# A change to a kernel

A Trainium2 kernel in raw Bass. Each change is traced through the code before it is run; then its result is given, and at the end why.

## The inputs

From the reference program:

~~~python
D_MODEL = 1024
BATCH = 1
SEQ = 2048
DEPTH = 1
DN_HEADS = 4
DN_HEAD_DIM = 128
DN_WIDTH = DN_HEADS * DN_HEAD_DIM
DN_CONV = 5
DN_CHUNK = 64
N_DIR = 2
SWA_Q_HEADS = 8
SWA_KV_HEADS = 2
SWA_HEAD_DIM = 64
SWA_WIDTH = SWA_Q_HEADS * SWA_HEAD_DIM
SWA_KV_WIDTH = SWA_KV_HEADS * SWA_HEAD_DIM
WINDOW = 128
BLOCK = 128
ROPE_THETA = 10000.0
EPS = 1e-6
MIX_WIDTH = DN_WIDTH + SWA_WIDTH
SPLITS = (DN_WIDTH, DN_WIDTH, DN_WIDTH, DN_WIDTH, N_DIR * DN_HEADS, N_DIR * DN_HEADS,
          SWA_WIDTH, SWA_KV_WIDTH, SWA_KV_WIDTH, SWA_WIDTH)
IN_WIDTH = 4 * DN_WIDTH + 2 * N_DIR * DN_HEADS + 2 * SWA_WIDTH + 2 * SWA_KV_WIDTH
CHUNK = 64
N_LEFT_CHUNKS = 8
BAND = (N_LEFT_CHUNKS + 1) * CHUNK
ATT_HEADS = 8
ATT_HEAD_DIM = 64
D_ATT = ATT_HEADS * ATT_HEAD_DIM
D_CONV = D_MODEL // 2
CONV_WIDTH = 3
MAX_REL = 128
N_REL = 2 * MAX_REL + 1
NEG_BIG = -1e30
IN_SIZES = (D_ATT, D_ATT, D_ATT, D_ATT, D_CONV, D_CONV, D_CONV, D_CONV, D_MODEL, D_MODEL)
IN_COLS = sum(IN_SIZES)
def setup_inputs(seed=0):
    out = dict(first_inputs(seed))
    for name, value in second_inputs(seed + 1).items():
        if name != "x":
            out[name + "_2"] = value
    return out
def setup_inputs(seed=0):
    import zlib
    import numpy as np
    out = dict(_drawn_inputs(seed))
    spreads = {}
    factors = {'norm_w': 3.812,
     'dn_out_norm_w': 19.309,
     'swa_q_norm_w': 8.0,
     'swa_k_norm_w': 8.0,
     'swa_sinks': 8.0,
     'rel_bias_2': 64.0,
     'conv_b_2': 64.0,
     'norm_g_2': 8.0,
     'w_att_out_2': 5.694}
    for name, (base, spread) in spreads.items():
        noise = np.random.default_rng([zlib.crc32(name.encode()), seed]).standard_normal(out[name].shape)
        drawn = base * np.exp(spread * noise) if base else spread * noise
        out[name] = __import__('jax').numpy.asarray(drawn.astype(out[name].dtype))
    for name, factor in factors.items():
        out[name] = (out[name] * factor).astype(out[name].dtype)
    return out
~~~

## The kernel

This version passes the check below. Parts that the changes do not touch are left out, as marked.

~~~python
from contextlib import ExitStack
import numpy as np
import concourse.bass as bass
from concourse import mybir
F32 = mybir.dt.float32
F32R = mybir.dt.float32r
I32 = mybir.dt.int32
ALU = mybir.AluOpType
ACT = mybir.ActivationFunctionType
AX_X = mybir.AxisListType.X
P = 128
SEQ = 2048
# ... lines 13 to 21 left out
DN_TILES = 3 * DN_W // P
GATES = 8
ROW_COLS = 784
ROW_GROUP = ROW_COLS // 2
BETA_AT = 0
SWQ_AT = 16
SWV_AT = SWQ_AT + 640
SW_HEADS = 8
HD = 64
C_ID, C_TRIF, C_TRIB, C_ONES, C_MINF, C_MINB, C_MAXF, C_MAXB = range(8)
C_BAND = 8
N_CONST = 11
# ... lines 34 to 58 stand in the diff
        return [self.sem(f"{name}{i}") for i in range(n)]
def split_products(nc, out, parts, first=True, last=True):
    n = len(parts)
    for i, (ah, al, bh, bl) in enumerate(parts):
        nc.tensor.matmul(out, ah, bh, start=(first and i == 0), stop=False)
        nc.tensor.matmul(out, ah, bl, start=False, stop=False)
        mm = nc.tensor.matmul(out, al, bh, start=False, stop=(last and i == n - 1))
    return mm
def of_pair(j, t):
    return 2 * j + t, t % 2, j + t // 2
def tile_pairs(eng, step, peel=1):
    H = TILES // 2
    with eng.Fori(0, H - peel) as j:
        for t in range(2):
            step(j, t, 2 * peel + 1 - t)
    for j in range(H - peel, H):
# ... lines 75 to 81 stand in the diff
        wrow = c.sb("wrow", [P, DM])
        ident = c.sb("ident", [P, P])
        stat = [c.sb(f"stat{s}", [P, 4, 2]) for s in range(2)]
        pt = [c.ps(f"pt{s}", [P, DM]) for s in S]
        w_in = c.sem("w_in")
        const_in = c.sem("const_in")
        x_in = c.sems("x_in", 4)
        sumsq = c.sems("sumsq", 2)
        var_ready = c.sems("var_ready", 2)
        rms_ready = c.sems("rms_ready", 2)
        rstd_ready = c.sems("rstd_ready", 2)
        xs_ready = c.sems("xs_ready", 4)
# ... lines 94 to 100 stand in the diff
            with eng.Fori(0, N - 1) as j:
                for p in range(2):
                    step(j, p, True)
            for p in range(2):
                step(N - 1, p, p == 0)
        def slots(j, p):
            return [(2 * (p % 2) + e, j + p // 2, j * (4 * P) + (2 * p + e) * P) for e in range(2)]
        @block.sync
        def _(sp):
            for s in S:
                sp.dma_start(xb[s][:], x[s]).then_inc(x_in[s], 16)
                if s == 1:
# ... lines 113 to 120 left out
        def _(act):
# ... lines 122 to 130 left out
            def step(j, p, more):
                if more:
                    roots(j, p + 1)
                for s, u, at in slots(j, p):
                    act.wait_ge(turned[s], u + 1 + START)
                    nc.scalar.copy(hi[:, :, bass.ds(at, P)], pt[s][:].rearrange("p (k t) -> p k t", k=KT)).then_inc(
# ... lines 137 to 139 left out
        def _(dve):
# ... lines 141 to 152 left out
            def step(j, p, more):
                if more:
                    norms(j, p + 1)
                for s, u, at in slots(j, p):
                    dve.wait_ge(hi_ready[s], u + 1 + START)
                    nc.vector.tensor_tensor(lo[:, :, bass.ds(at, P)], pt[s][:].rearrange("p (k t) -> p k t", k=KT),
                                            hi[:, :, bass.ds(at, P)].bitcast(F32), ALU.subtract).then_inc(
# ... lines 160 to 172 left out
                    mm.then_inc(turned[s], 1)
def weight_tiles(c):
    raw = [c.sb(f"wraw{s}", [P, KT, P]) for s in range(2)]
    whi = [c.sb(f"whi{s}", [P, KT, P], F32R) for s in range(2)]
    wlo = [c.sb(f"wlo{s}", [P, KT, P], F32R) for s in range(2)]
    return raw, whi, wlo
def feature_tile(nc, out, whi, wlo, hi, lo):
    for g in range(GROUPS):
        at = slice(g * NCOL, (g + 1) * NCOL)
        mm = split_products(nc, out[:, at], [(whi[:, k, :], wlo[:, k, :], hi[:, k, at], lo[:, k, at])
                                             for k in range(KT)])
    return mm
# ... lines 185 to 191 stand in the diff
        acc = [c.sb(f"acc{s}", [P, SEQ]) for s in range(2)]
        pp = [c.ps(f"pp{s}", [P, SEQ]) for s in range(2)]
        taps_in = c.sem("taps_in")
        w_in = c.sems("w_in", 2)
        hi_ready = c.sems("hi_ready", 2)
        lo_ready = c.sems("lo_ready", 2)
        product = c.sems("product", 2)
        copied = c.sems("copied", 2)
        edges = c.sem("edges")
        tap_done = c.sems("tap_done", 2)
        silu_done = c.sems("silu_done", 2)
        stored = c.sems("stored", 2)
        piece_product = c.sems("piece_product", GROUPS)
# ... lines 205 to 211 stand in the diff
        @block.sync
        def _(sp):
            def load(n):
                s = n % 2
                if n >= 2:
                    sp.wait_ge(lo_ready[s], n // 2 + START)
                sp.dma_start(raw[s][:], w_tiles[n]).then_inc(w_in[s], 16)
            load(0)
            load(1)
            sp.dma_start(taps[:], conv_w.rearrange("n p t -> p n t")).then_inc(taps_in, 16)
            load(2)
            for n in range(LAST):
# ... lines 224 to 298 left out
                pe.wait_ge(copied[s], n // 2 + START)
                feature_tile(nc, pp[s], whi[s], wlo[s], hi, lo).then_inc(product[s], 1)
            s = LAST % 2
            pe.wait_ge(lo_ready[s], LAST // 2 + 1 + START)
            pe.wait_ge(copied[s], LAST // 2 + START)
            for g, at in enumerate(cols):
                split_products(nc, pp[s][:, at], [(whi[s][:, k, :], wlo[s][:, k, :], hi[:, k, at], lo[:, k, at])
                                                  for k in range(KT)]).then_inc(piece_product[g], 1)
def rows_prepare(nc, w_groups, hi, lo, rows, consts, qkv, pack):
    WR = ROW_GROUP
    NG = 2
# ... lines 310 to 316 stand in the diff
        wlo = c.sb("wlo", [P, KT, WR], F32R)
        ob = [c.sb(f"ob{s}", [P, WR]) for s in S]
        ident = c.sb("ident", [P, P])
        tri = c.sb("tri", [P, 2, P])
        fm = [c.sb(f"fm{s}", [P, 3, 2, P]) for s in range(3)]
        sq = c.sb("sq", [P, 4, P])
        norm = c.sb("norm", [P, 4, 4])
        q_tok = c.sb("q_tok", [P, C2])
        out = [c.sb(f"out{s}", [P, 7, C2]) for s in S]
        pp = [c.ps(f"pp{s}", [P, NCOL]) for s in S]
        qk_p = [c.ps(f"qk_p{s}", [P, 4, P]) for s in S]
# ... lines 328 to 341 left out
        v_copied = c.sem("v_copied")
        summed = c.sem("summed")
        eps_added = c.sem("eps_added")
        rooted = c.sem("rooted")
        inverted = c.sem("inverted")
        scale_ready = c.sem("scale_ready")
        normed = c.sems("normed", 2)
        fm_turned = c.sem("fm_turned")
        fm_copied = c.sem("fm_copied")
        gram_done = c.sem("gram_done")
        kk_copied = c.sem("kk_copied")
# ... lines 353 to 359 stand in the diff
        @block.sync
        def _(sp):
            def load_w(n):
                s = n % 2
                if n >= 2:
                    sp.wait_ge(lo_ready[s], n // 2 + START)
                sp.dma_start(raw[s][:], w_groups[n // 4][:, pieces(n % 4), :]).then_inc(w_in[s], 16)
            def load_fm(v):
                i, h = divmod(v, 2)
                if v >= 3:
                    sp.wait_ge(tok_turned, v - 2 + START)
# ... lines 371 to 421 left out
        def _(pe):
# ... lines 423 to 442 left out
            def unit(u, part):
# ... lines 444 to 448 left out
                for a in range(2 * part, 2 * part + 2):
                    if t == 0:
                        pe.wait_ge(lo_ready[a % 2], 2 * g + a // 2 + 1 + START)
                    mm = split_products(nc, pp[s][:, 0:WR], [(hi[:, k, at], lo[:, k, at], whi[:, k, :], wlo[:, k, :])
                                                             for k in range(2 * a, 2 * a + 2)],
                                        first=(a == 0), last=(a == 3))
# ... lines 455 to 555 left out
                if v + 1 < HALVES:
                    front(v + 1)
                dve.wait_ge(gram_done, v + 1 + START)
                dve.wait_ge(gram_stored[s], 32 * (v // 2) + START)
                for d in S:
                    ins = nc.vector.tensor_tensor(out[s][:, 5 * (1 - d), :].rearrange("p (h t) -> p h t", h=2),
                                                  kq_p[:, 0:2, :],
                                                  tri[:, d, :].unsqueeze(1).to_broadcast([P, 2, P]), ALU.mult)
                ins.then_inc(kq_masked, 1)
GA, GB = 2, 4
G_CUM, G_NBETA = range(GA)
G_BETA, G_EREST, G_NBETAE, G_ETOT = range(GB)
# ... lines 568 to 574 stand in the diff
        ob = [c.sb(f"ob{s}", [P, WIDTH]) for s in range(2)]
        logits = c.sb("logits", [P, TILES, 2 * GATES])
        tri = c.sb("tri", [P, 3, P])
        bias = c.sb("bias", [P, GATES])
        alog = c.sb("alog", [P, GATES])
        rate = c.sb("rate", [P, GATES])
        x = c.sb("x", [P, TILES, GATES])
        low = c.sb("low", [P, TILES, GATES])
        e = c.sb("e", [P, TILES, GATES])
        ln = c.sb("ln", [P, TILES, GATES])
        beta = c.sb("beta", [P, TILES, GATES])
        g = c.sb("g", [P, TILES, GATES])
# ... lines 587 to 602 left out
        negated = c.sem("negated")
        low_ready = c.sem("low_ready")
        exp_ready = c.sem("exp_ready")
        one_added = c.sem("one_added")
        log_ready = c.sem("log_ready")
        soft_ready = c.sem("soft_ready")
        rated = c.sem("rated")
        decay_ready = c.sem("decay_ready")
        summed = c.sem("summed")
        cum_ready = c.sem("cum_ready")
        rest_ready = c.sem("rest_ready")
        ecum_ready = c.sem("ecum_ready")
# ... lines 615 to 621 stand in the diff
        def _(sp):
            def store(t):
                sp.wait_ge(copied[t % 2], t // 2 + 1 + START)
                sp.dma_start(out[t], ob[t % 2][:]).then_inc(stored[t % 2], 16)
            for a, ks in enumerate(pieces):
                sp.dma_start(raw[:, ks, :], w_group[:, ks, :]).then_inc(w_in[a], 16)
            sp.dma_start(logits[:], rows[:, :, BETA_AT:BETA_AT + 2 * GATES].rearrange("t p c -> p t c")).then_inc(
                loaded, 16)
            sp.dma_start(tri[:, 0:2, :], consts[:, C_TRIF * P:(C_TRIB + 1) * P].rearrange(
                "p (a b) -> p a b", a=2)).then_inc(loaded, 16)
            sp.dma_start(tri[:, 2, :], consts[:, C_ONES * P:(C_ONES + 1) * P]).then_inc(loaded, 16)
            sp.dma_start(bias[:], dt_bias.to_broadcast([P, GATES])).then_inc(loaded, 16)
# ... lines 634 to 715 left out
        def _(pe):
            for t in range(TILES):
# ... lines 718 to 727 left out
                for a, ks in enumerate(pieces):
                    if t == 0:
                        pe.wait_ge(lo_ready[a], 1 + START)
                    mm = split_products(nc, pp[s][:], [(hi[:, k, at], lo[:, k, at], whi[:, k, :], wlo[:, k, :])
                                                       for k in range(ks.start, ks.stop)], first=(a == 0), last=(a == 3))
                mm.then_inc(product[s], 1)
def delta_scan(nc, consts, z_masks, t1_masks, pack, gates, o):
    W = DN_W
    NL = len(LEVELS) - 2
    HP = P // 2
    QP = P // 4
    D = range(2)
# ... lines 740 to 746 stand in the diff
        tmask = c.sb("tmask", [P, 2, QP], I32)
        kk = [c.sb(f"kk{d}", [P, W]) for d in D]
        ga = [c.sb(f"ga{d}", [P, GA, 4]) for d in D]
        pk = [[c.sb(f"pk{d}{b}", [P, 2, 5, W // 2]) for b in B] for d in D]
        gb = [[c.sb(f"gb{d}{b}", [P, GB, 4]) for b in B] for d in D]
        dec = [c.sb(f"dec{d}", [P, 4, P]) for d in D]
        erow = [[c.sb(f"erow{d}{b}", [P, W]) for b in B] for d in D]
        neg_m = [[c.sb(f"neg_m{d}{b}", [P, 4, P]) for b in B] for d in D]
        a_t = [[c.sb(f"a_t{d}{b}", [P, 4, P]) for b in B] for d in D]
        kdec = [[c.sb(f"kdec{d}{b}", [P, 4, P]) for b in B] for d in D]
        qg = [[c.sb(f"qg{d}{b}", [P, 4, P]) for b in B] for d in D]
        vb = [c.sb(f"vb{d}", [P, 4, P]) for d in D]
# ... lines 759 to 788 left out
        x_done = c.sems("x_done", 2)
        x_copied = c.sems("x_copied", 2)
        uf_copied = c.sems("uf_copied", 2)
        v_gated = c.sems("v_gated", 2)
        gated = c.sems("gated", 2)
        a_ready = c.sems("a_ready", 2)
        ks_done = c.sems("ks_done", 2)
        vd_done = c.sems("vd_done", 2)
        vnew_done = c.sems("vnew_done", 2)
        vnew_copied = c.sems("vnew_copied", 2)
        o_done = c.sems("o_done", 2)
        o_copied = c.sems("o_copied", 2)
# ... lines 801 to 807 stand in the diff
        def heads(ap):
            return ap.rearrange("p (h t) -> p h t", h=4)
        def pairs(ap):
            return ap.rearrange("p (c e) t -> p c e t", c=2)
        def packed_heads(d, b, name):
            return pk[d][b][:, :, part(d, name), :].rearrange("p c (e t) -> p c e t", e=2)
        def gate(ap):
            return ap.rearrange("p (c e) -> p c e", c=2).unsqueeze(3).to_broadcast([P, 2, 2, P])
        def half(ap, b, odd):
            return ap.rearrange("p h (a two b) -> p h a two b", two=2, b=b)[:, :, :, odd, :]
        def packed(ap, b):
            return ap.rearrange("p (h a b) -> p h a b", h=4, b=b)
# ... lines 820 to 1258 left out
                    level_u(0, n, d)
            for d in D:
                last_y(0, 0, d)
            for d in D:
                last_x(0, d)
            for d in D:
                turn_u1(1, d)
            steps(step)
def gates_rope(nc, w_tiles, hi, lo, gate_out, consts, rows, norm_row, cos, sin, out):
    NH = 10
    W = NH * HD
    HH = HD // 2
# ... lines 1271 to 1277 stand in the diff
        wlo = [c.sb(f"wlo{s}", [P, KT, P], F32R) for s in S]
        ob = [c.sb(f"ob{s}", [P, NCOL]) for s in S]
        ident = c.sb("ident", [P, P])
        wrow = c.sb("wrow", [P, 2, HD])
        x = [c.sb(f"x{s}", [P, NH, HD]) for s in range(4)]
        tab = [c.sb(f"tab{s}", [P, 2, 2, HD]) for s in S]
        cw = [c.sb(f"cw{s}", [P, 2, 2, HD]) for s in S]
        sw = [c.sb(f"sw{s}", [P, 2, 2, HD]) for s in S]
        sq = c.sb("sq", [P, NH, HD])
        st = [c.sb(f"st{s}", [P, 4, 2, NH]) for s in S]
        xc = c.sb("xc", [P, NH, HD])
        xr = [c.sb(f"xr{s}", [P, NH, HD]) for s in S]
# ... lines 1290 to 1301 left out
        tab_in = c.sems("tab_in", 2)
        cos_ready = c.sems("cos_ready", 2)
        sin_ready = c.sems("sin_ready", 2)
        squared = c.sems("squared", 2)
        summed = c.sems("summed", 2)
        eps_added = c.sems("eps_added", 2)
        rooted = c.sems("rooted", 2)
        inverted = c.sems("inverted", 2)
        cosed = c.sems("cosed", 2)
        sined = c.sems("sined", 2)
        added = c.sems("added", 2)
        scaled = c.sems("scaled", 2)
# ... lines 1314 to 1320 stand in the diff
            def load_x(t):
                if t >= 4:
                    sp.wait_ge(cosed[t % 2], (t - 4) // 2 + 1 + START)
                    sp.wait_ge(sined[t % 2], (t - 4) // 2 + 1 + START)
                sp.dma_start(x[t % 4][:], rows[t, :, SWQ_AT:SWQ_AT + W].rearrange("p (h d) -> p h d", h=NH)).then_inc(
                    x_in[t % 4], 16)
            def load_tables(p):
                s = p % 2
                if p >= 2:
                    sp.wait_ge(cos_ready[s], p // 2 + START)
                    sp.wait_ge(sin_ready[s], p // 2 + START)
                at = slice(2 * p, 2 * p + 2)
# ... lines 1333 to 1542 left out
                unit(2 * p)
                if p > 0:
                    turn(2 * p - 1)
                unit(2 * p + 1)
                turn(2 * p)
            turn(TILES - 1)
def attention(nc, name, consts, load_tile, n_kt, bias_of, bias_shape, load_bias, sink_rows, lanes, shapes, span, out,
              ahead_load=None, gate_fm=None):
    key_tile, value_at = lanes
    nq, nk_tiles, vw = shapes
    first, end, ahead = span
    scale = float(HD) ** -0.5
# ... lines 1555 to 1561 stand in the diff
        qr = c.sb("qr", [P, nq, SEQ])
        kr = c.sb("kr", [P, nk_tiles, SEQ])
        vr = c.sb("vr", [P, TILES, vw])
        q = [c.sb(f"q{s}", [P, nq, P]) for s in S]
        k = [c.sb(f"k{s}", [P, nk_tiles, n_kt * P]) for s in S]
        v = [c.sb(f"v{s}", [P, n_kt, vw]) for s in S]
        neg = [c.sb(f"neg{g}", [P, n_kt * P]) for g in G]
        pr = [[c.sb(f"pr{r}{g}", [P, n_kt * P]) for g in G] for r in S]
        prt = [[c.sb(f"prt{r}{g}", [P, n_kt * P]) for g in G] for r in S]
        nmx = [c.sb(f"nmx{s}", [P, 8]) for s in S]
        den = [c.sb(f"den{s}", [P, 4, 8]) for s in S]
        rden = [c.sb(f"rden{half}", [P, 2, P]) for half in S]
# ... lines 1574 to 1591 left out
        turned = c.sems("turned", 2)
        pt_copied = c.sems("pt_copied", 2)
        weighed = c.sems("weighed", 2)
        sink_diff = c.sems("sink_diff", 2)
        sink_exp = c.sems("sink_exp", 2)
        den_sum = c.sems("den_sum", 2)
        inverted = c.sems("inverted", 2)
        den_inv = c.sems("den_inv", 2)
        spread_done = c.sems("spread_done", 2)
        rd_copied = c.sems("rd_copied", 2)
        normed = c.sems("normed", 2)
        half_done = c.sems("half_done", 2)
# ... lines 1604 to 1614 stand in the diff
                eng.wait_ge(sem, count + START)
        def fixed(t):
            lo = max(0, t + ahead + 1 - n_kt)
            n = min(TILES, t + ahead + 1) - lo
            return t, t // 2, t % 2, lo, n, (n_kt - (t + ahead + 1 - lo)) * P
        def in_loop(j, t):
            return 2 * j + t, j + t // 2, t % 2, 2 * j + (t + ahead + 1 - n_kt), n_kt, 0
        def program(eng, tile, flush=None):
            for t in range(first):
                tile(fixed(t - 1) if t else None, fixed(t), fixed(t + 1))
            with eng.Fori(0, (end - first) // 2) as j:
                for t in (first, first + 1):
# ... lines 1627 to 1634 left out
        def _(sp):
            load_tile(sp, 0, qr, kr, vr, tile_in)
            sp.dma_start(ident[:], consts[:, C_ID * P:(C_ID + 1) * P]).then_inc(const_in, 16)
            for part in range(bias_parts):
                load_bias(sp, bias, part).then_inc(bias_in[part], 16)
# ... lines 1640 to 1656 left out
        def _(pool):
            def tile(before, now, after):
# ... lines 1659 to 1663 left out
                nc.gpsimd.tensor_copy(q[s][:], qr[:, :, bass.ds(t * P, P)]).then_inc(qv_staged[s], 1)
                nc.gpsimd.tensor_copy(v[s][:, 0:n, :], vr[:, bass.ds(lo, n), :]).then_inc(qv_staged[s], 1)
            program(pool, tile)
        @block.tensor
        def _(pe):
# ... lines 1669 to 1729 left out
            def flush(last):
                behind(last, None, 0)
                values(last, PAIRS - 1)
                spread(last, 1)
            program(pe, tile, flush)
        @block.vector
        def _(dve):
            def stage_k(now, a):
# ... lines 1738 to 1740 left out
                nc.vector.tensor_copy(k[s][:, a, 0:n * P], kr[:, a, bass.ds(lo * P, n * P)]).then_inc(k_staged[s], 1)
# ... lines 1742 to 1779 left out
            def tile(before, now, after):
                t, u, s, lo, n, b0 = now
                for m in range(PAIRS):
                    if before is None and not sinks:
                        dve.wait_ge(bias_in[m], 16 + START)
# ... lines 1785 to 1811 left out
            def flush(last):
                finish(last, 0)
                denominators(last, 1)
                finish(last, 1)
            for a in range(nk_tiles):
                stage_k(fixed(0), a)
            if sinks:
# ... lines 1819 to 1821 left out
                dve.wait_ge(bias_in[0], 16 + START)
            program(dve, tile, flush)
        @block.scalar
        def _(act):
# ... lines 1826 to 1851 left out
            def store(now):
                t, u, s, lo, n, b0 = now
                act.wait_ge(normed[s], u + 1 + START)
                act.dma_start(out[:, :, bass.ds(t * P, P)].rearrange("m p t -> p m t"), ob[s][:]).then_inc(
                    stored[s], 16)
            def tile(before, now, after):
                for m in range(PAIRS):
# ... lines 1859 to 1863 left out
                    for g in G:
# ... lines 1865 to 1867 left out
                        if m == 0 and g == 0 and gb is not None:
                            t, u, s = now[0:3]
                            act.dma_start(gb[s][:], gate_fm[:, :, bass.ds(t * P, P)].rearrange("m p t -> p m t")).then_inc(
# ... lines 1871 to 1874 left out
                            sink_exponent(now, 0)
                    if m == 3 and before:
                        store(before)
            def flush(last):
                copy_spread(last, 0)
                for g in G:
                    copy_turned(last, PAIRS - 1, g)
                if sinks:
                    sink_exponent(last, 1)
                copy_spread(last, 1)
                store(last)
# ... lines 1886 to 1892 stand in the diff
        whi = c.sb("whi", [P, KT, DM], F32R)
        wlo = c.sb("wlo", [P, KT, DM], F32R)
        of = [c.sb(f"of{s}", [P, 2, W]) for s in S]
        mix = [c.sb(f"mix{s}", [P, W]) for s in S]
        gate = [c.sb(f"gate{s}", [P, W]) for s in S]
        sw = [c.sb(f"sw{s}", [P, 4, P]) for s in S]
        gsw = [c.sb(f"gsw{s}", [P, 4, P]) for s in S]
        xin = [c.sb(f"xin{s}", [P, DM]) for s in S]
        sq = c.sb("sq", [P, W])
        st = [c.sb(f"st{s}", [P, 4, 4]) for s in S]
        mhi = [c.sb(f"mhi{s}", [P, KT, P], F32R) for s in S]
        mlo = [c.sb(f"mlo{s}", [P, KT, P], F32R) for s in S]
        pt = [c.ps(f"pt{s}", [P, W]) for s in S]
        pp = [c.ps(f"pp{s}", [P, DM]) for s in S]
        const_in = c.sem("const_in")
        names = ("rows_in x_in summed2 squared summed eps_added rooted inverted normed weighted gated sw_gated turned hi_ready lo_ready product added stored").split()
# ... lines 1909 to 1915 stand in the diff
            for d in range(2):
                eng.dma_start(of[s][:, d, :], delta_o[d, i]).then_inc(m["rows_in"][s], 16)
            eng.dma_start(gate[s][:], gate_rows[i]).then_inc(m["rows_in"][s], 16)
            at = bass.ds(i * P, P)
            eng.dma_start(sw[s][:], sw_fm[:, :, at].rearrange("m p t -> p m t")).then_inc(m["rows_in"][s], 16)
            eng.dma_start(gsw[s][:], gate_fm[:, :, at].rearrange("m p t -> p m t")).then_inc(m["rows_in"][s], 16)
        def load_x(sp, j, t):
            i, s, u = of_pair(j, t)
            sp.dma_start(xin[s][:], x[i]).then_inc(m["x_in"][s], 16)
        @block.sync
        def _(sp):
# ... lines 1927 to 2052 left out
                    mm = split_products(nc, pp[s][:, a:a + NCOL],
                                        [(mhi[s][:, k, :], mlo[s][:, k, :], whi[:, k, a:a + NCOL],
                                          wlo[:, k, a:a + NCOL]) for k in range(KT)])
                mm.then_inc(m["product"][s], 1)
            pe.wait_ge(const_in, 32 + START)
            turn(0, 0)
            for a in range(4):
                pe.wait_ge(wlo_ready[a], 1 + START)
            tile_pairs(pe, step)
N_COMB = 7
A11, A12, A22, S1, S3, S2, S4 = range(N_COMB)
HALF = SEQ // 2
# ... lines 2065 to 2071 stand in the diff
        wrow = c.sb("wrow", [P, DM])
        ident = c.sb("ident", [P, P])
        stat = [c.sb(f"stat{s}", [P, 4, 2]) for s in S]
        cb = [c.sb(f"cb{s}", [P, N_COMB, K4W, P]) for s in S]
        pt = [c.ps(f"pt{s}", [P, KT, P]) for s in range(4)]
        w_in = c.sem("w_in")
        const_in = c.sem("const_in")
        x_in = c.sems("x_in", 4)
        sumsq = c.sems("sumsq", 2)
        var_ready = c.sems("var_ready", 2)
        rms_ready = c.sems("rms_ready", 2)
        rstd_ready = c.sems("rstd_ready", 2)
        xs_ready = c.sems("xs_ready", 4)
        turned = c.sems("turned", 4)
        top_ready = c.sems("top_ready", 2)
        a22_ready = c.sems("a22_ready", 2)
        s1_ready = c.sems("s1_ready", 2)
        low_ready = c.sems("low_ready", 2)
        s2_ready = c.sems("s2_ready", 2)
        s4_ready = c.sems("s4_ready", 2)
        top_hi = c.sem("top_hi")
        low_hi = c.sem("low_hi")
        mid_hi = c.sem("mid_hi")
        low_lo = c.sem("low_lo")
        top_lo = c.sem("top_lo")
# ... lines 2097 to 2103 stand in the diff
            return (TILES // 2) * (1 - n % 2) + 4 * e + n // 2
        def place(n):
            return n // 2
        @block.sync
        def _(sp):
            def load(n):
                for e in S:
                    s = 2 * (n % 2) + e
                    if n >= 2:
                        sp.wait_ge(xs_ready[s], n // 2 + START)
                    sp.dma_start(xb[s][:], x[tile(n, e)]).then_inc(x_in[s], 16)
# ... lines 2115 to 2250 left out
def project_second(nc, w_tiles, conv_w, consts, chi, clo, later, raw, qk, v_rows, z, yconv, sig):
    KINDS = second_units()
    NU = len(KINDS)
    UNITS = [(R, j, KINDS[j]) for R in range(2) for j in range(NU)]
    N = len(UNITS)
    PAD = 2
    PLAIN = {"qk": (qk, 0), "z": (z, 6), "sig": (sig, 16)}
    ROWS_OF = (1, 0, 0, 1)
    COLS_OF = (1, 0, 1, 0)
    def kind(u):
        return UNITS[u][2] if 0 <= u < N else None
    def count(kinds, u):
        return sum(1 for w in range(u) if kind(w) in kinds)
    def plain(u):
# ... lines 2265 to 2271 stand in the diff
        whi = [c.sb(f"whi{i}", [P, K4W, P], F32R) for i in range(STEPS)]
        wlo = [c.sb(f"wlo{i}", [P, K4W, P], F32R) for i in range(STEPS)]
        a_raw = [c.sb(f"araw{s}", [P, 2, K4W, P]) for s in range(3)]
        p1 = c.sb("p1", [P, NCOL])
        u2 = c.sb("u2", [P, NCOL])
        u3 = c.sb("u3", [P, NCOL])
        ob = [c.sb(f"ob{s}", [P, 2, NCOL]) for s in S]
        gu = c.sb("gu", [P, HALF + PAD])
        acc = c.sb("acc", [P, HALF])
        carry = c.sb("carry", [P, 4, PAD])
        cw = c.sb("cw", [P, 4, 4])
        ident = c.sb("ident", [P, P])
# ... lines 2284 to 2298 left out
        u2_added = c.sem("u2_added")
        u3_added = c.sem("u3_added")
        u4_added = c.sem("u4_added")
        added = c.sems("added", 4)
        shaped = c.sems("shaped", 4)
        stored = c.sems("stored", 4)
        v_turned = c.sems("v_turned", 2)
        v_copied = c.sems("v_copied", 2)
        v_stored = c.sem("v_stored")
        edge = c.sem("edge")
        gated = c.sem("gated")
        conv_done = c.sem("conv_done")
# ... lines 2311 to 2317 stand in the diff
            return pp[(STEPS * u + i) % BANKS]
        def out_block(b):
            return ob[COLS_OF[b]][:, ROWS_OF[b], :]
        def block_free(eng, b, u):
            before = kind(u - 1)
            if before in PLAIN:
                eng.wait_ge(stored[b], 16 * plain(u) + START)
            elif before == "v":
                eng.wait_ge(v_turned[b % 2], 2 * count(("v",), u) - (1 if b < 2 else 0) + START)
            elif before == "gate":
                eng.wait_ge(gated, count(("gate",), u) + START)
            elif before == "mix":
                eng.wait_ge(y_done, count(("mix",), u) + START)
        @block.sync
        def _(sp):
# ... lines 2333 to 2383 left out
            for u in range(N):
                last = u == NU - 1
# ... lines 2386 to 2394 left out
                if last:
# ... lines 2396 to 2401 left out
                if last:
# ... lines 2403 to 2405 left out
                if last:
# ... lines 2407 to 2409 left out
                if last:
# ... lines 2411 to 2413 left out
                if last:
# ... lines 2415 to 2622 left out
        def _(pe):
# ... lines 2624 to 2640 left out
            for u in range(N):
# ... lines 2642 to 2650 left out
                if u > 0:
                    turn_v(C12, u - 1)
                    turn_v(C21, u - 1)
                pe.wait_ge(u4_added, u + START)
                step(u, T3)
                pe.wait_ge(added[C11], u + START)
                step(u, T1)
                pe.wait_ge(added[C12], u + START)
                step(u, B21)
                pe.wait_ge(added[C21], u + START)
                step(u, B22)
                pe.wait_ge(p1_copied, u + 1 + START)
# ... lines 2663 to 2669 stand in the diff
        alo = c.sb("alo", [P, K4, SEQ], F32R)
        chi = c.sb("chi", [P, K4, SEQ], F32R)
        clo = c.sb("clo", [P, K4, SEQ], F32R)
        raw = c.sb("raw", [P, 2 * K4, P])
        whi = [c.sb(f"whi{s}", [P, 2 * K4, P], F32R) for s in S]
        wlo = [c.sb(f"wlo{s}", [P, 2 * K4, P], F32R) for s in S]
        sg = c.sb("sg", [P, 2, SEQ])
        ya = c.sb("ya", [P, SEQ])
        yb = c.sb("yb", [P, SEQ])
        pa = c.ps("pa", [P, SEQ])
        pc = c.ps("pc", [P, SEQ])
        a_in = c.sems("a_in", GROUPS)
        c_in = c.sems("c_in", GROUPS)
        a_hi = c.sem("a_hi")
        a_lo = c.sem("a_lo")
        c_hi = c.sem("c_hi")
        c_lo = c.sem("c_lo")
        w_in = c.sem("w_in")
        w_hi = c.sem("w_hi")
        w_lo = c.sem("w_lo")
        sig_in = c.sem("sig_in")
        prod_a = c.sem("prod_a")
        prod_c = c.sem("prod_c")
        a_done = c.sem("a_done")
# ... lines 2694 to 2700 stand in the diff
            sp.dma_start(raw[:, 0:K4, :], w_att[i]).then_inc(w_in, 16)
            sp.dma_start(raw[:, K4:2 * K4, :], w_conv[i]).then_inc(w_in, 16)
        def load_sig(sp, i):
            sp.dma_start(sg[:, 0, :], sig[i]).then_inc(sig_in, 16)
            sp.dma_start(sg[:, 1, :], sig[i + KT]).then_inc(sig_in, 16)
        @block.sync
        def _(sp):
            def next_w(i):
                sp.wait_ge(w_lo, i + 1 + START)
                sp.wait_ge(c_lo, GROUPS + START)
                load_w(sp, i + 1)
            def step(i, more):
# ... lines 2713 to 2750 left out
        def _(dve):
# ... lines 2752 to 2754 left out
            def step(i, s, more):
# ... lines 2756 to 2762 left out
                nc.vector.tensor_tensor(yb[:], pc[:], sg[:, 1, :], ALU.mult).then_inc(c_done, 1)
# ... lines 2764 to 2779 left out
        def _(pe):
# ... lines 2781 to 2783 left out
            def emit(i, s):
                pe.wait_ge(w_lo, i + 1 + START)
                for out_ps, h, l, k0, done, free in ((pa, ahi, alo, 0, prod_a, a_done), (pc, chi, clo, K4, prod_c, c_done)):
                    pe.wait_ge(free, i + START)
                    for g in G:
                        mm = chain(out_ps, s, h, l, k0, g)
                    mm.then_inc(done, 1)
            pe.wait_ge(w_lo, 1 + START)
            for g in G:
                pe.wait_ge(c_lo, g + 1 + START)
                last_c = chain(pc, 0, chi, clo, K4, g)
                pe.wait_ge(a_lo, g + 1 + START)
                last_a = chain(pa, 0, ahi, alo, 0, g)
            last_c.then_inc(prod_c, 1)
            last_a.then_inc(prod_a, 1)
            emit(1, 1)
            with pe.Fori(1, KT // 2) as j:
# ... lines 2801 to 2807 stand in the diff
        whi = c.sb("whi", [P, KT, DM], F32R)
        wlo = c.sb("wlo", [P, KT, DM], F32R)
        mt = [c.sb(f"mt{s}", [P, KT, P]) for s in S]
        mhi = [c.sb(f"mhi{s}", [P, KT, P], F32R) for s in S]
        mlo = [c.sb(f"mlo{s}", [P, KT, P], F32R) for s in S]
        xin = [c.sb(f"xin{s}", [P, DM]) for s in S]
        total = [c.sb(f"total{s}", [P, DM]) for s in S]
        y = [c.sb(f"y{s}", [P, DM]) for s in S]
        st = [c.sb(f"st{s}", [P, 4]) for s in S]
        pp = [c.ps(f"pp{s}", [P, DM]) for s in S]
        const_in = c.sem("const_in")
        w_in = c.sems("w_in", 4)
        names = ("m_in x_in hi_ready lo_ready product added squared eps_added rooted inverted normed stored").split()
# ... lines 2821 to 2827 stand in the diff
            sp.dma_start(mt[s][:], m_fm[:, :, bass.ds(j * (2 * P) + t * P, P)].rearrange("k p t -> p k t")).then_inc(
                m["m_in"][s], 16)
        def load_x(sp, j, t):
            i, s, u = of_pair(j, t)
            sp.dma_start(xin[s][:], x[i]).then_inc(m["x_in"][s], 16)
        @block.sync
        def _(sp):
            def step(j, t, follow):
                i, s, u = of_pair(j, t)
                if follow > 1:
                    sp.wait_ge(m["lo_ready"][s], u + 1 + START)
                    sp.wait_ge(const_in, 16 + START)
# ... lines 2840 to 2911 left out
        def _(pe):
# ... lines 2913 to 2922 left out
            for a in range(4):
                pe.wait_ge(wlo_ready[a], 1 + START)
                for b in (0, NCOL):
                    mm = split_products(nc, pp[0][:, b:b + NCOL],
                                        [(mhi[0][:, k, :], mlo[0][:, k, :], whi[:, k, b:b + NCOL],
                                          wlo[:, k, b:b + NCOL]) for k in range(a * KT // 4, (a + 1) * KT // 4)],
                                        first=(a == 0), last=(a == 3))
# ... lines 2930 to 2934 left out
def build(nc, d, out, scratch, stage=lambda name: True):
# ... lines 2936 to 2968 left out
    if stage("dense2"):
        with nc.sbuf_tensor("h2_hi", [P, N_COMB, 4, K4W, P], F32R) as chi, \
                nc.sbuf_tensor("h2_lo", [P, N_COMB, 4, K4W, P], F32R) as clo, \
                nc.sbuf_tensor("w2_raw", [P, 2, 2, K4W, P], F32) as w_raw:
            quads = [[w_raw[:, r, q] for q in range(2)] for r in range(2)]
            norm_combine(nc, "n2", x1, d["norm_g"], d["consts"], chi, clo, h_later, d["w_second"], quads)
            project_second(nc, d["w_second"], d["conv2"], d["consts"], chi, clo, h_later, quads, qk_fm, v_rows, z_fm,
                           yconv_fm, sig_fm)
    if stage("ca"):
        chunk_attention(nc, d, qk_fm, v_rows, z_fm, att_fm)
    if stage("merge"):
# ... lines 2980 to 2985 stand in the diff
        sp.dma_start(qr[:, :, at], qk_fm[0:4, :, at].rearrange("m p t -> p m t")).then_inc(sem, 16)
        sp.dma_start(kr[:, :, at], qk_fm[4:8, :, at].rearrange("m p t -> p m t")).then_inc(sem, 16)
        sp.dma_start(vr[:, bass.ds(t, 1), :], v_rows[t].unsqueeze(1)).then_inc(sem, 16)
    load_tile.n_dma = 3
    attention(nc, "ca", d["consts"], load_tile, 5, lambda bias, h: bias[:, h, :], [P, 8, 5 * P],
              lambda sp, bias, m: sp.dma_start(bias[:, 2 * m:2 * m + 2, :], d["rel_bias"][:, 2 * m:2 * m + 2, :]), None,
              (lambda m: m, lambda m, g: HD * (2 * m + g)), (4, 4, 512), (5, TILES - 1, 0), out,
              gate_fm=z_fm)
def window_attention(nc, d, rope_fm, rows, out, ahead_load):
    def load_tile(sp, t, qr, kr, vr, sem):
        at = bass.ds(t * P, P)
        sp.dma_start(qr[:, :, at], rope_fm[t, :, 0:4, :]).then_inc(sem, 16)
        sp.dma_start(kr[:, :, at], rope_fm[t, :, 4:5, :]).then_inc(sem, 16)
        sp.dma_start(vr[:, bass.ds(t, 1), :], rows[t, :, SWV_AT:SWV_AT + P].unsqueeze(1)).then_inc(sem, 16)
# ... lines 3000 to 3004 left out
def host_layout(inputs):
# ... lines 3006 to 3036 left out
    return {
# ... lines 3038 to 3066 left out
        "z_masks": np.stack(z_masks, axis=1).astype(np.int32),
        "t1_masks": np.stack(t1_masks, axis=1).astype(np.int32),
# ... lines 3069 to 3082 left out
~~~

## The check

Each version is built for the chip and then run in the instruction-level simulator with its race detector on. The run must end, and the outputs must be finite and agree with the reference within bounds. A version can fail by a data race, a semaphore race, a deadlock, NaN or inf, wrong values, a read of memory that it has not written, or a refusal by the build. The simulator fills memory that was never written with NaN and refuses most reads of bytes that still belong to an earlier tile.

## Change 1, to the kernel above

~~~diff
--- before.py
+++ after.py
@@ -34,25 +34,30 @@
 LEVELS = (1, 2, 4, 8, 16, 32, 64)
 HUGE = 3e38
 START = 1
+USED = []
 class Ctx:
-    def __init__(self, nc, name):
-        self.nc, self.name, self.stack, self.used = nc, name, ExitStack(), []
+    def __init__(self, nc, name, last):
+        self.nc, self.name, self.stack, self.used, self.last = nc, name, ExitStack(), [], last
     def __enter__(self):
         self.stack.__enter__()
         return self
     def __exit__(self, *e):
         r = self.stack.__exit__(*e)
         if e[0] is None:
-            self.nc.clear_and_free_semaphores(self.used)
-            self.nc.all_engine_barrier()
+            self.last.extend(self.used)
         return r
+    def open_block(self):
+        if self.last:
+            self.nc.clear_and_free_semaphores(self.last)
+            self.last.clear()
+        return self.stack.enter_context(self.nc.Block())
     def sb(self, name, shape, dt=F32):
         return self.stack.enter_context(self.nc.sbuf_tensor(f"{self.name}_{name}", shape, dt))
     def ps(self, name, shape):
         return self.stack.enter_context(self.nc.psum_tensor(f"{self.name}_{name}", shape, F32))
     def sem(self, name):
         self.used.append(self.nc.alloc_semaphore(f"{self.name}_{name}"))
-        engines = (self.nc.gpsimd, self.nc.scalar, self.nc.vector, self.nc.tensor, self.nc.sync)
+        engines = (self.nc.gpsimd, self.nc.scalar, self.nc.vector, self.nc.tensor)
         engines[len(self.used) % len(engines)].sem_inc(self.used[-1], START)
         return self.used[-1]
     def sems(self, name, n):
@@ -75,7 +80,7 @@
         for t in range(2):
             step(j, t, TILES - 1 - (2 * j + t))
 def norm_transpose(nc, name, x, norm_row, consts, hi, lo):
-    with Ctx(nc, name) as c:
+    with Ctx(nc, name, USED) as c:
         S = range(4)
         xb = [c.sb(f"x{s}", [P, DM]) for s in S]
         xs = [c.sb(f"xs{s}", [P, DM]) for s in S]
@@ -94,7 +99,7 @@
         turned = c.sems("turned", 4)
         hi_ready = c.sems("hi_ready", 4)
         lo_ready = c.sems("lo_ready", 4)
-        block = c.stack.enter_context(nc.Block())
+        block = c.open_block()
         N = TILES // 4
         def pairs(eng, step, first=lambda: None):
             first()
@@ -185,7 +190,7 @@
 def project_conv(nc, w_tiles, conv_w, hi, lo, out):
     PAD = DN_TAPS // 2
     LAST = DN_TILES - 1
-    with Ctx(nc, "pc") as c:
+    with Ctx(nc, "pc", USED) as c:
         raw, whi, wlo = weight_tiles(c)
         taps = c.sb("taps", [P, DN_TILES, DN_TAPS])
         pre = [c.sb(f"pre{s}", [P, SEQ + 2 * PAD]) for s in range(2)]
@@ -205,7 +210,7 @@
         piece_copied = c.sems("piece_copied", GROUPS)
         piece_tap = c.sems("piece_tap", GROUPS)
         piece_silu = c.sems("piece_silu", GROUPS)
-        block = c.stack.enter_context(nc.Block())
+        block = c.open_block()
         cols = [slice(g * NCOL, (g + 1) * NCOL) for g in range(GROUPS)]
         ends = [NCOL * (g + 1) - PAD for g in range(GROUPS - 1)] + [SEQ]
         pieces = [slice(a, b) for a, b in zip([0] + ends[:-1], ends)]
@@ -310,7 +315,7 @@
     UNITS = NG * TILES
     HALVES = 2 * TILES
     C2 = 2 * P
-    with Ctx(nc, "rp") as c:
+    with Ctx(nc, "rp", USED) as c:
         S = range(2)
         raw = [c.sb(f"wraw{s}", [P, 2, WR]) for s in S]
         whi = c.sb("whi", [P, KT, WR], F32R)
@@ -353,7 +358,7 @@
         kq_masked = c.sem("kq_masked")
         kv_stored = c.sems("kv_stored", 2)
         gram_stored = c.sems("gram_stored", 2)
-        block = c.stack.enter_context(nc.Block())
+        block = c.open_block()
         by_kind = qkv.rearrange("(a h) p t -> p a h t", a=3)
         def pieces(a):
             return slice(2 * a, 2 * a + 2)
@@ -568,7 +573,7 @@
 def gate_rows_decays(nc, w_group, hi, lo, out, consts, rows, dt_bias, a_log, gates):
     WIDTH = 512
     N = TILES * GATES
-    with Ctx(nc, "pg") as c:
+    with Ctx(nc, "pg", USED) as c:
         raw = c.sb("wraw", [P, KT, WIDTH])
         whi = c.sb("whi", [P, KT, WIDTH], F32R)
         wlo = c.sb("wlo", [P, KT, WIDTH], F32R)
@@ -615,7 +620,7 @@
         act_packed = c.sem("act_packed")
         dve_packed = c.sem("dve_packed")
         gates_stored = c.sem("gates_stored")
-        block = c.stack.enter_context(nc.Block())
+        block = c.open_block()
         pieces = [slice(a * KT // 4, (a + 1) * KT // 4) for a in range(4)]
         cums = sums[:, 0, 0:N].rearrange("p (t g) -> p t g", g=GATES)
         @block.sync
@@ -740,7 +745,7 @@
     B = range(2)
     at_half = [slice(g * HP, (g + 1) * HP) for g in B]
     cols = [slice(h * P, (h + 1) * P) for h in range(4)]
-    with Ctx(nc, "ds") as c:
+    with Ctx(nc, "ds", USED) as c:
         ident = c.sb("ident", [P, P])
         idc = c.sb("idc", [P, HP])
         zmask = c.sb("zmask", [P, 2 * NL, QP], I32)
@@ -801,7 +806,7 @@
         kv_done = c.sems("kv_done", 2)
         state_done = c.sems("state_done", 2)
         stored = c.sems("stored", 2)
-        block = c.stack.enter_context(nc.Block())
+        block = c.open_block()
         N_CONST_DMA = 5
         def tile_of(d, i):
             return i if d == 0 else i * -1 + (TILES - 1)
@@ -1271,7 +1276,7 @@
     KINDS = ((0, 8), (8, 10))
     UNITS = 4 * GROUPS
     PAIRS = TILES // 2
-    with Ctx(nc, "gr") as c:
+    with Ctx(nc, "gr", USED) as c:
         S = range(2)
         raw = c.sb("wraw", [P, KT, P])
         whi = [c.sb(f"whi{s}", [P, KT, P], F32R) for s in S]
@@ -1314,7 +1319,7 @@
         turned = c.sems("turned", 2)
         turn_copied = c.sems("turn_copied", 2)
         rope_stored = c.sem("rope_stored")
-        block = c.stack.enter_context(nc.Block())
+        block = c.open_block()
         N_CONST = 48
         @block.sync
         def _(sp):
@@ -1555,7 +1560,7 @@
     S = range(2)
     G = range(2)
     PAIRS = 4
-    with Ctx(nc, name) as c:
+    with Ctx(nc, name, USED) as c:
         ident = c.sb("ident", [P, P])
         bias = c.sb("bias", bias_shape)
         sink = c.sb("sink", [P, 2, 8])
@@ -1604,11 +1609,11 @@
         half_gated = c.sem("half_gated")
         gate_in = c.sems("gate_in", 2)
         stored = c.sems("stored", 2)
-        block = c.stack.enter_context(nc.Block())
+        bias_in = c.sems("bias_in", PAIRS)
+        block = c.open_block()
         sinks = sink_rows is not None
         n_const = 1 + 2 * sinks
         bias_parts = 1 if sinks else PAIRS
-        bias_in = c.sems("bias_in", PAIRS)
         LD = load_tile.n_dma
         def wait(eng, sem, count):
             if not (isinstance(count, int) and count <= 0):
@@ -1886,7 +1891,7 @@
             program(act, tile, flush)
 def mix_output(nc, consts, delta_o, norm_row, sw_fm, gate_rows, gate_fm, raw, x, out):
     W = DN_W
-    with Ctx(nc, "mo") as c:
+    with Ctx(nc, "mo", USED) as c:
         S = range(2)
         ident = c.sb("ident", [P, P])
         wrow = c.sb("wrow", [P, P])
@@ -1909,7 +1914,7 @@
         m = {n: c.sems(n, 2) for n in names}
         whi_ready = c.sems("whi_ready", 4)
         wlo_ready = c.sems("wlo_ready", 4)
-        block = c.stack.enter_context(nc.Block())
+        block = c.open_block()
         H = TILES // 2
         def load_rows(eng, j, t):
             i, s, u = of_pair(j, t)
@@ -2065,7 +2070,7 @@
 K4W = KT // 2
 def norm_combine(nc, name, x, norm_row, consts, chi, clo, later, w_first, w_raw):
     PAIRS = TILES // 2
-    with Ctx(nc, name) as c:
+    with Ctx(nc, name, USED) as c:
         S = range(2)
         xb = [c.sb(f"x{s}", [P, DM]) for s in range(4)]
         xs = [c.sb(f"xs{s}", [P, DM]) for s in range(4)]
@@ -2097,7 +2102,7 @@
         mid_lo = c.sem("mid_lo")
         stored = c.sem("stored")
         w_ahead = c.sem("w_ahead")
-        block = c.stack.enter_context(nc.Block())
+        block = c.open_block()
         TOP, LOW, MID = slice(A11, A12 + 1), slice(A22, S3 + 1), slice(S2, S4 + 1)
         STORED, KEPT = range(2)
         def tile(n, e):
@@ -2265,7 +2270,7 @@
         return count(PLAIN, u)
     def shapes(b, u):
         return count(("z", "sig", "mix") if b in (C12, C22) else ("z", "sig"), u)
-    with Ctx(nc, "pj") as c:
+    with Ctx(nc, "pj", USED) as c:
         S = range(2)
         t1 = c.sb("t1", [P, K4W, P])
         t2 = c.sb("t2", [P, K4W, P])
@@ -2311,7 +2316,7 @@
         mixed = c.sem("mixed")
         y_done = c.sem("y_done")
         y_stored = c.sem("y_stored")
-        block = c.stack.enter_context(nc.Block())
+        block = c.open_block()
         raw_of = {B11: raw[0][0], T1: t1[:], T2: t2[:], B22: raw[1][1], T3: raw[0][1], B21: raw[1][0], T4: raw[1][0]}
         vo = [gu[:, PAD:PAD + NCOL], gu[:, PAD + NCOL:PAD + HALF], acc[:, 0:NCOL], acc[:, NCOL:HALF]]
         def bank(u, i):
@@ -2663,7 +2668,7 @@
                 step(u, T4)
 def merge_branches(nc, att_fm, yconv, w_att, w_conv, sig, out):
     K4 = 4
-    with Ctx(nc, "mb") as c:
+    with Ctx(nc, "mb", USED) as c:
         S = range(2)
         G = range(GROUPS)
         ahi = c.sb("ahi", [P, K4, SEQ], F32R)
@@ -2694,7 +2699,7 @@
         c_done = c.sem("c_done")
         m_done = c.sem("m_done")
         stored = c.sem("stored")
-        block = c.stack.enter_context(nc.Block())
+        block = c.open_block()
         cols = [slice(g * NCOL, (g + 1) * NCOL) for g in G]
         az = [v.rearrange("p (k t) -> p k t", k=K4) for v in (sg[:, 0, :], sg[:, 1, :], ya[:], yb[:])]
         def load_w(sp, i):
@@ -2801,7 +2806,7 @@
                 for s in S:
                     emit(2 * j + s, s)
 def final_output(nc, m_fm, w_out, x, norm_row, out):
-    with Ctx(nc, "fo") as c:
+    with Ctx(nc, "fo", USED) as c:
         S = range(2)
         wrow = c.sb("wrow", [P, DM])
         raw = c.sb("raw", [P, KT, DM])
@@ -2821,7 +2826,7 @@
         m = {n: c.sems(n, 2) for n in names}
         whi_ready = c.sems("whi_ready", 4)
         wlo_ready = c.sems("wlo_ready", 4)
-        block = c.stack.enter_context(nc.Block())
+        block = c.open_block()
         H = TILES // 2
         def load_m(sp, j, t):
             i, s, u = of_pair(j, t)
@@ -2980,6 +2985,9 @@
         merge_branches(nc, att_fm, yconv_fm, d["w_att2"], d["w_conv2"], sig_fm, m_fm)
     if stage("final"):
         final_output(nc, m_fm, d["w_out2"], x1, d["final_norm"], out)
+    nc.clear_and_free_semaphores(USED)
+    USED.clear()
+    nc.all_engine_barrier()
 def chunk_attention(nc, d, qk_fm, v_rows, z_fm, out):
     def load_tile(sp, t, qr, kr, vr, sem):
         at = bass.ds(t * P, P)
~~~

### Trace

1. Hunks in order.
- Hunk 1: new module list `USED`; `Ctx` takes `last`; `__exit__` no longer clears semaphores or runs `all_engine_barrier()`, it only does `self.last.extend(self.used)`; new `open_block` clears and frees the semaphores in `last`, then enters `nc.Block()`; `sem` drops `nc.sync` from the engines that do the START increment (five engines become four).
- The paired hunks in `norm_transpose`, `project_conv`, `rows_prepare`, `gate_rows_decays`, `delta_scan`, `gates_rope`, `mix_output`, `norm_combine`, `project_second`, `merge_branches`, `final_output`: pass `USED`, and replace `c.stack.enter_context(nc.Block())` by `c.open_block()`.
- `attention`: the same, and `bias_in = c.sems("bias_in", PAIRS)` moves above the block opening.
- `build`: at the end, `clear_and_free_semaphores(USED)`, `USED.clear()`, `all_engine_barrier()`.

2. Semaphore timeline, old form. Stage k allocates its semaphores, each gets `sem_inc(..., START)` from one of the engines, the block runs, the block exits, then clear, free and a barrier. START is 1, and every printed wait adds `+ START`. So a wait for n passes only if the START increment has landed too; `wait_ge(x_in, 16 + START)` needs 17. This makes the wait itself order the increment: no wait can be met without it, provided no later increment overshoots.

3. Timeline, new form. Stage k ends with its block exit. Stage k+1 allocates its semaphores while those of stage k are still held, so the numbers are disjoint. The START increments of stage k+1 go out on gpsimd, scalar, vector and tensor. Then `open_block` clears stage k's semaphores, frees them, and enters the block. Stage k+2 may get stage k's numbers.

4. Does `last.clear()` run on the right list? `USED` is one object, passed by reference; `__exit__` extends it and `open_block` clears it in place. `self.used` is a separate list per stage. For the first stage `USED` is empty and the clear is skipped. At the end `build` clears the last stage's. If `build` runs twice in one process, `USED` is emptied at the end of the first. It closes there. `__exit__` runs `self.stack.__exit__` first, then extends; both orders keep the same content.

5. Count of live semaphores. The chip has 256 per NeuronCore by the Trainium skill's overview page. Two neighbouring stages are now live together at allocation. Printed sums: `mix_output` has 18 names times 2, 36, plus `const_in`, plus 8, plus whatever is left out: about 45 to 50. `attention` prints 12 pairs, 24, plus `half_gated`, `gate_in` 2, `stored` 2, `bias_in` 4, plus up to some 18 left-out lines of one or two each: around 70. `delta_scan` prints 12 pairs plus `kv_done`, `state_done`, `stored` and some 30 left-out lines of about two each: perhaps 80 to 90. `gates_rope` prints 12 pairs, `turned`, `turn_copied` and one, plus left-out lines: 45 to 60. `gate_rows_decays` about 45. `rows_prepare` about 35. The largest neighbouring pair is `delta_scan` with `attention`, at most about 150. The hardware count of 256 is not reached on these figures; how many the builder reserves is not printed. No certain overflow.

6. Can a START increment of stage k+1 race a clear? The clear covers stage k's numbers only, disjoint from stage k+1's since those are freed only in `clear_and_free_semaphores` after allocation. The number freed there can be reissued at stage k+2. Its START increment by, say, the vector queue stands in program order after stage k+1's block. The clear of those numbers came before that block. Question: is the clear, on whichever engine issues it, ordered before that engine-crossing increment? Between lie the entry and exit of stage k+1's block. If the block's exit has an all-engine barrier, the clear, on its engine's queue before the block, precedes the barrier, and the increment follows it. That is ordered. The old code relied on the explicit `all_engine_barrier()` because the increment followed immediately after the clear; in the new one a whole block lies between. It closes if the block ends with a barrier.

7. Is the clear of stage k ordered after stage k's waits? In the old form, the clear came directly after the block's exit, with no explicit barrier between `self.stack.__exit__` and the clear. So the clear in the passing version already rests on the block's exit putting the engines together, or on a barrier inside `clear_and_free_semaphores`. In the new form only START increments and nothing else lie between block exit and clear. Nothing weakens there.

8. Data across stages. Stage k+1's block reuses stage k's SBUF and PSUM bytes. Before, block exit, clear and barrier separated them. Now the block exit separates them and the explicit barrier is gone. Do any data-touching instructions sit outside blocks? In the printed text all `dma_start` and engine work sits under `@block.<engine>`; `sb` and `ps` only allocate. Loads ahead, such as `h_later` or `w_raw`, stand in blocks. DMA completion at stage end: the stores need a final wait in the block, such as the `stored` waits; if the old form lacked one, the clear would already have raced with DMA increments. Those waits are in left-out lines, and the diff does not touch them.

9. START increments without the barrier: may an engine enter the block and act on a semaphore before another engine's START increment? A sync wait such as `sp.wait_ge(lo_ready[s], n // 2 + START)` needs the START, else it waits. Case: n = 2, `n // 2 + START` is 2, needing one START and one real increment. Reversed order, real before START, leaves value 1 and the wait holds until START lands. Since the increment always lands eventually, no deadlock. For a DMA semaphore the value 16 without START is below 17. So late STARTs only delay. A wait with `count` 0, such as `pe.wait_ge(copied[s], 0 + START)`, asks for 1: real increments of `copied` can come only after `product`, which comes after this wait, so only START can meet it.

10. Could a wait for n be met by a different mix of increments, in the race detector's sense? Every wait equals START plus all real increments needed. The old form had the same mix with the increments issued between the barrier and the block's entry, also without a barrier after them: in the old code `sem` ran `sem_inc` and then `nc.Block()` directly. The change adds the clear in that gap, nothing less. One START in five in the old form was on `nc.sync`, now on the remaining four; `len(self.used) % len(engines)` stays within 0 to 3, so the index is legal, and only the distribution shifts. An engine that increments and waits on its own semaphore has the increment earlier in its queue.

11. START after the removed barrier: can stage k+1's START on an engine run while stage k's others still work? The numbers are disjoint from stage k. Any that were used before were last used by stage k-1 or earlier, and cleared before stage k's block. As in step 6, ordered by that block's entry and exit, even if one engine passes stage k's end early: for the increment to precede the clear, an engine would have to pass stage k's whole block before the clearing engine reached its start, and the stages' waits between engines, with the exit barrier, forbid it.

12. `attention`: `bias_in` previously was allocated after `nc.Block()` was entered, so its START increments were emitted after the block's entry but before the engine bodies. With `open_block`, allocation after it could take freed numbers just cleared, with an unordered START. The move above `c.open_block()` puts `bias_in` among the disjoint numbers. `PAIRS` is defined at the top as 4, before use. `bias_in` is still used as `bias_in[part]` and `dve.wait_ge(bias_in[m], 16 + START)`. Other allocations after a block opening: none in the printed text of other stages; the few lines after each opening show only constants and helpers.

13. Nested contexts: `dense2` has `norm_combine` then `project_second` in sequence, not nested; `h2_hi` tensors are opened outside both. `Ctx` is never entered inside another in the printed part. So `USED` holds exactly one stage's list at each `open_block` after the first.

14. Final tail: the last block exits, then clear of `final_output`'s, then barrier, as before. `stage` skipping a step leaves `USED` to the next one; harmless.

15. Weighing. The riskiest spot is reuse of a stage's numbers two stages later without the barrier; the stage's block between the clear and the reissue closes it. What remains is semaphore capacity with two stages live, estimated at most about 150, and the strength of the block's exit, on which the earlier clear already rested. The forecast is a pass.

Verdict before the run: it passes the check (chance of passing: 80 in 100).

### Result

The version failed with a semaphore race.

~~~text
SemaphoreRace: Activation (I-31274) increments semaphore 140:mb_c_hi from 2 to 3 and is not ordered after DVE (I-31320)'s wait for it >= 2, which can be met by PE (I-31178) (incremented it to 1) and also by this update: on hardware the wait may pass after either.
~~~

## Trying a fix

PE's START takes mb_c_hi to 1. DVE's wait for 2 should count that START and one Activation increment, but Activation's second update, 2 to 3, follows neither DVE's wait nor PE's START, so two Activation updates alone could meet it. Counting from `a_in`, `c_hi` is the eleventh semaphore of `merge_branches`: 11 % 5 = 1 put its START on scalar, its own producer, whereas 11 % 4 = 3 puts it on tensor. The four-engine tuple set this off. `c_lo`, the twelfth, moved from vector to gpsimd and likely has the same slip. A repair must order each START before run-ahead increments. Restoring `nc.sync` mends every placement at once and needs no barrier between the stages; renaming or reordering single semaphores would miss others.

~~~diff
--- before.py
+++ after.py
@@ -58,5 +58,5 @@
     def sem(self, name):
         self.used.append(self.nc.alloc_semaphore(f"{self.name}_{name}"))
-        engines = (self.nc.gpsimd, self.nc.scalar, self.nc.vector, self.nc.tensor)
+        engines = (self.nc.gpsimd, self.nc.scalar, self.nc.vector, self.nc.tensor, self.nc.sync)
         engines[len(self.used) % len(engines)].sem_inc(self.used[-1], START)
         return self.used[-1]
~~~

Every semaphore gets its START from the engine that gave it in the passing version; `bias_in` stays last in `attention`, so its indices hold too. The deferred clear and the dropped per-stage barrier remain. The removed barrier stood before the STARTs, so it did not order them against the next block. The new risk is a START on sync for a number reused two stages later, which rests on the block exit ordering sync after the clear. A pass is likely. Chance of passing: 85 in 100.

The patched version passed the check.

The run confirms that the five-engine tuple clears the message with the deferred clear and dropped per-stage barriers kept; the patched version was not run on a chip. It puts the START of `mb_c_hi` ahead of Activation's own increments by queue order, without a new wait, but gives up the change's removal of `nc.sync` from the STARTs. That `c_lo` slipped too, and that single reorderings "would miss others", are guesses at left-out lines; no run tested either. The place of `c_hi` as eleventh takes `GROUPS` as 4, whose definition is left out; the PE START in the message agrees with it. That a repair "must" order each START first is too strict: ordering Activation's second update after DVE's wait would also meet the rule.

## Why change 1 failed

For a wait for at least a count, an uncounted increment is safe when it is ordered after the wait or after the counted increments. Before the change, modulus five put this START in its producer's own queue, ahead of all its increments.

On a chip, value 2 means at least one ACT increment either way, and the Trainium skill gives ScalarE a strict FIFO queue. By that arithmetic the reported wait passes no earlier than intended, so only the checker objects (not run on a chip).

The trace in hindsight. Step 10 went wrong. It asked the right question, then closed it with "only the distribution shifts" and "The old form had the same mix". It checked that the index was legal, not which engine each semaphore now got.

Step 2 had stated the condition, "provided no later increment overshoots", and step 9 tested it only for one early increment. Its conclusion that late STARTs only delay holds for the data behind the reported wait but leaves out the checker's rule on an uncounted increment that is not ordered.

Most of the effort went to the removed barrier and the clears. The patched version keeps those edits, so they alone did not produce this message. No second fault showed.

To carry over. When a change alters the length of a list indexed by a running count modulo that length, recompute which engine gets each initial increment. Then look at each wait that counts that initial increment: an increment it does not count is safe when it is ordered after the wait or after the increments it counts, as for `c_hi` when Activation makes them all in queue order.
